# A change to a kernel

A Trainium2 kernel in raw Bass. Each change is traced through the code before it is run; then its result is given, and at the end why.

## The inputs

From the reference program:

~~~python
D_MODEL = 1024
BATCH = 1
SEQ = 256
DEPTH = 1
HEAD_DIM = 64
N_BRANCHES = 4
BRANCH_WIDTH = D_MODEL // 4
A_HEADS = BRANCH_WIDTH // HEAD_DIM
A_PATTERNS = ((128, 1), (512, 4), (2048, 16))
A_BLOCK = 128
B_HEADS = BRANCH_WIDTH // HEAD_DIM
B_LATENT = D_MODEL // 16
IDX_HEADS = 8
IDX_DIM = 32
TOPK_MAX = 256
TOPK_DIV = 4
Q_BLOCK = 128
C_HEADS = 4
C_KEY_DIM = 32
C_VAL_DIM = BRANCH_WIDTH // C_HEADS
C_GATE_RANK = 16
C_GATE_TAU = 16.0
C_CHUNK = 64
D_HEADS = 4
D_HEAD_SIZE = BRANCH_WIDTH // D_HEADS
D_DECAY_RANK = 16
D_ICLR_RANK = 16
D_GATE_RANK = 32
D_GN_EPS = 64e-5
D_IN_WIDTH = 3 * BRANCH_WIDTH + D_DECAY_RANK + D_ICLR_RANK + D_GATE_RANK
RPB_BUCKETS = 32
RPB_MAX_DIST = 2048
RPB_HEADS = A_HEADS + B_HEADS
MOE_GROUPS = 4
MOE_PER_GROUP = 8
MOE_EXPERTS = MOE_GROUPS * MOE_PER_GROUP
MOE_TOPK = 2
MOE_HIDDEN = 256
DN_ALPHA = (2 * DEPTH) ** 0.25
DN_BETA = (8 * DEPTH) ** -0.25
LN_EPS = 1e-5
IN_WIDTH = sum(w for _, w in IN_SPLITS)
DEPTH_2 = 2
GRID_W = 64
def setup_inputs(seed=0):
    out = dict(first_inputs(seed))
    for name, value in second_inputs(seed + 1).items():
        if name != "x":
            out[name + "_2"] = value
    return out
def setup_inputs(seed=0):
    import zlib
    import numpy as np
    out = dict(_drawn_inputs(seed))
    spreads = {}
    factors = {'b_kv_gain': 5.534,
     'c_a_up': 2.863,
     'c_norm_gain': 4.887,
     'd_w2': 4.626,
     'd_a0': 6.289,
     'd_k_k': 8.0,
     'd_k_a': 4.491,
     'd_gn_w': 6.473,
     'd_gn_b': 8.0,
     'ln_b': 3.063,
     'router_g_bias': 8.0,
     'router_e_bias': 7.97,
     'ctx_2': 5.646,
     'l0_q_gain_2': 8.0,
     'l0_k_gain_2': 8.0,
     'l0_rpb_2': 8.0,
     'l0_ln1_b_2': 2.796,
     'l0_conv_b_2': 8.0,
     'l0_ln2_b_2': 2.796,
     'l1_cq_gain_2': 8.0,
     'l1_ckv_gain_2': 8.0,
     'l1_w_uq_2': 5.625,
     'l1_ln1_b_2': 2.926,
     'l1_conv_b_2': 36.273,
     'l1_ln2_b_2': 2.868}
    for name, (base, spread) in spreads.items():
        noise = np.random.default_rng([zlib.crc32(name.encode()), seed]).standard_normal(out[name].shape)
        drawn = base * np.exp(spread * noise) if base else spread * noise
        out[name] = __import__('jax').numpy.asarray(drawn.astype(out[name].dtype))
    for name, factor in factors.items():
        out[name] = (out[name] * factor).astype(out[name].dtype)
    return out
~~~

## The kernel

This version passes the check below. Parts that the changes do not touch are left out, as marked.

~~~python
import math
from contextlib import ExitStack
import numpy as np
import concourse.bass as bass
from concourse import mybir
F32 = mybir.dt.float32
F32R = mybir.dt.float32r
ALU = mybir.AluOpType
ACT = mybir.ActivationFunctionType
AX = mybir.AxisListType
P = 128
D = 1024
KC = D // P
S = 256
NBANK = 8
RING = 6
# ... lines 17 to 23 stand in the diff
TAKEN = -3e38
ALPHA1 = 2.0 ** 0.25
ALPHA2 = 4.0 ** 0.25
# ... lines 27 to 29 left out
ADA = 6 * D
# ... lines 31 to 45 left out
def stream_plan():
    order = [("in", 26), ("ada0", ADA // 128), ("ada1", ADA // 128), ("merge", 40), ("out", 8)]
# ... lines 48 to 51 left out
    first, at = {}, 0
    for name, n in order:
        first[name] = at
# ... lines 55 to 63 stand in the diff
    for e in range(EXPERTS):
        tiles += [("gate", e), ("up", e)]
        if e:
            tiles.append(("down", e - 1))
    return tiles + [("down", EXPERTS - 1)]
def columns(items):
    at, out = 0, {}
    for name, n in items:
        out[name] = (at, n)
        at += n
    return out, at
# ... lines 75 to 89 left out
def build(nc, wall, consts, params, xin, ctxin, rpb_pad, out, upto=99):
    first, n_tiles, stage_tiles = stream_plan()
    split_order = [first[st] + n for st in SPLIT for n in range(stage_tiles[st])]
    split_at = {t: i for i, t in enumerate(split_order)}
    whole_at = {t: i for i, t in enumerate(t for t in range(n_tiles) if t not in split_at)}
    moe0 = first["moe"]
    split0 = split_at[moe0]
    def run_end(t):
        while t < n_tiles and (t in split_at) == ((t - 1) in split_at or t == 0):
            t += 1
        return t
    with ExitStack() as ctx:
        def sb(name, shape, dtype=F32):
            return ctx.enter_context(nc.sbuf_tensor(name, shape, dtype))
# ... lines 104 to 111 left out
        w_hi = sb("w_hi", [P, SPLIT_RING, TILE], F32R)
        w_lo = sb("w_lo", [P, SPLIT_RING, TILE], F32R)
# ... lines 114 to 129 left out
        ps = [ctx.enter_context(nc.psum_tensor(f"bank{b}", [P, 512], F32))[:, :] for b in range(NBANK)]
# ... lines 131 to 136 left out
        class Arena:
            def __init__(self, region, size, start=0, region_f32r=None):
                self.region, self.size, self.at, self.region_f32r = region, size, start, region_f32r
            def take_f32r(self, *shape):
                return self.take(*shape, region=self.region_f32r)
            def take(self, *shape, region=None):
                n = int(np.prod(shape))
                a = (self.region if region is None else region)[:, self.at:self.at + n]
                self.at += n
                assert self.at <= self.size, (self.at, self.size)
# ... lines 147 to 175 left out
        att1_L = bA.take(3, S)
        att1_P = bA.take(NP, S)
        att1_PT = bA.take(NP, 2, P)
# ... lines 179 to 244 left out
        att2_P = aP.take(NP, 512)
        att2_PT = aP.take(NP, 4, P)
# ... lines 247 to 261 left out
        cq_hi, cq_lo = [ARR[:, a3.at + o:a3.at + o + 6 * S].rearrange("p (k t) -> p k t", k=6) for o in (0, 6 * S)]
# ... lines 263 to 271 left out
        scr_ada = nc.dram_tensor("ada_results", [2, 4, ADA], F32, kind="Internal").ap()
        scr_gate = nc.dram_tensor("gate_rows", [EXPERTS, S], F32, kind="Internal").ap()
        bank_ready = [sem(f"bank_ready{b}") for b in range(NBANK)]
        bank_free = [sem(f"bank_free{b}") for b in range(NBANK)]
# ... lines 276 to 282 left out
        att1, att2, att3 = [], [], []
        for br, (fq, fk, fv) in enumerate(((F["aq"], F["ak"], av), (F["bq"], None, vb))):
            for h in range(4):
                r = slice(64 * (h % 2), 64 * (h % 2) + 64)
                for i in range(2):
                    k = fk[r, h // 2, :] if br == 0 else F["ckv"][r, 0, :]
                    att1.append(spec(fq[r, h // 2, i * P:(i + 1) * P], k,
                                     [fv[:, t, h * 64:(h + 1) * 64] for t in range(2)],
                                     ysT[r, br, h // 2, i * P:(i + 1) * P], bias=bias1[:, 4 * br + h, i, :]))
        for h in range(16):
            r = slice(64 * (h % 2), 64 * (h % 2) + 64)
            for i in range(4):
# ... lines 295 to 301 left out
                if i < 2:
                    b = na_bias[:, h - 8, i, :] if h >= 8 else None
                    att2.append(spec(q[:, i * P:(i + 1) * P], kk, [V0[:, t, v0:v0 + 64] for t in range(4)], y, b, 512))
                else:
                    att2.append(spec(q[:, i * P:(i + 1) * P], kk[:, S:2 * S],
                                     [V0[:, t, v0:v0 + 64] for t in (2, 3)], y, None, S))
        for h in range(16):
            for i in range(2):
                att3.append(spec(q1[0:96, h, i * P:(i + 1) * P], kT1[0:96, h % 2, :],
# ... lines 311 to 313 left out
        def att_order(st, n):
            for i in range(n + NP):
                if st == "att3" and i % 2 == 0 and i < n:
                    yield ("kT", i // 2)
                if i < n:
                    yield (st, "S", i)
                if 0 <= i - NP + 1 < n:
# ... lines 321 to 327 stand in the diff
            return KC * "abcdef".index(which)
        FAM1 = ["N", "A", "GRB", "GAK", "GRK", "Vt", "Bt", "Kt"]
        FAM2 = ["D2", "D2t", "Z1", "W1", "D4", "D4t", "Z2", "W2", "D8", "D8t", "Z3", "W3", "Pm", "Pt", "P2t", "Y1", "T"]
        plan = []
        def add(*names):
            plan.extend(names)
        add(*[("in", b) for b in range(11)], "ckvms")
        add(*[("in", b) for b in range(11, 16)], "vb")
# ... lines 336 to 347 stand in the diff
            for what in ("X", "U", "Yc", "M"):
                if what == "M" and c == NCH - 1:
                    continue
# ... lines 351 to 356 left out
        add(("rt", 0), ("rt", 1), "BANK4", "gateT")
        plan.append("MOE")
        add(("mean", "b"), ("var", "b"))
        L0_ORDER = [("l0in", m) for m in range(7)] + [("qms", m) for m in range(5)] \
# ... lines 361 to 367 stand in the diff
                add(("l0g", j), ("l0v", j))
            add(*[("l0down", half, m) for m in range(KC)])
        add(("mean", "d"), ("var", "d"))
# ... lines 371 to 377 stand in the diff
                add(("l1g", j), ("l1v", j))
            add(*[("l1down", half, m) for m in range(KC)])
# ... lines 380 to 386 stand in the diff
                continue
# ... lines 388 to 404 stand in the diff
        def bank(eng, name):
            b, use = job[name]
            eng.wait_ge(bank_ready[b], use)
            return ps[b]
        def evacuated(eng, name):
            b, use = job[name]
            eng.wait_ge(bank_free[b], use)
        def frees(ins, name):
            ins.then_inc(bank_free[job[name][0]], 1)
# ... lines 414 to 417 left out
        def _(sp):
# ... lines 419 to 423 left out
            while t < n_tiles:
                old = t - RING
                place = split_at if old in split_at else whole_at
                freed = w_split if old in split_at else w_free
# ... lines 428 to 436 left out
                while t < end:
# ... lines 438 to 445 left out
        def _(gp_):
# ... lines 447 to 456 left out
            for l in range(2):
                for g in range(ADA // 512):
                    evacuated(gp_, ("ada", l, g // 2, g % 2))
# ... lines 460 to 463 left out
                for part, mat in enumerate((ada_mat, ada_mat_lo)):
# ... lines 465 to 481 left out
        @block.tensor
        def _(pe):
# ... lines 484 to 490 stand in the diff
                if use > 1:
                    pe.wait_ge(bank_free[b], use - 1)
                return ps[b]
# ... lines 494 to 496 left out
            def note(ins, done):
                if done is not None:
                    ins.then_inc(bank_ready[job[done][0]], 1)
                elif state["pending"] is not None:
                    ins.then_inc(*state["pending"])
                    state["pending"] = None
            def release():
                if state["held"]:
                    free = w_used if state["tile"] in split_at else w_free
                    more = 0
                    if state["pending"] is not None:
                        assert state["pending"][0] is free
                        more = state["pending"][1]
                    state["pending"] = (free, state["held"] + more)
                    state["held"] = 0
            def tile(stage, n):
                t = first[stage] + n
                if t != state["tile"]:
                    if state["tile"] is not None:
                        assert t == state["tile"] + 1, (stage, n, state)
                        release()
                    if t in split_at:
                        pe.wait_ge(w_split, split_at[t] + 1)
                    else:
                        pe.wait_ge(w_ready[t % RING], 16 * (t // RING + 1))
                    state["tile"], state["held"] = t, 1
                if t in split_at:
                    return w_hi[:, split_at[t] % SPLIT_RING, :], w_lo[:, split_at[t] % SPLIT_RING, :]
                return ring[:, t % RING, :]
            def hold(stage, n0, n):
                ws = [tile(stage, n0)]
                for q in range(1, n):
                    t = first[stage] + n0 + q
# ... lines 530 to 532 left out
                state["tile"], state["held"] = first[stage] + n0 + n - 1, n
                return ws
            def held_last():
                pe.wait_ge(w_ready[state["tile"] % RING], 16 * (state["tile"] // RING + 1))
            def split_sum(o, a, b_, start, stop, done=None, **kw):
                for n, (l, r) in enumerate(((a[0], b_[1]), (a[1], b_[0]), (a[0], b_[0]))):
                    ins = nc.tensor.matmul(o, l, r, start=start and n == 0, stop=stop and n == 2, **kw)
                    if n == 2 and done is not None:
# ... lines 541 to 546 left out
            def split_linear(name, stage, n0, nk, x, o, each=None):
                for k in range(nk):
                    if each is not None:
                        pe.wait_ge(each[0], each[1] + k + 1)
                    w = tile(stage, (n0 + k) // BLOCKS)
                    split_product(o, w, (n0 + k) % BLOCKS, x[0][:, k, :],
                                  x[1][k] if isinstance(x[1], list) else x[1][:, k, :], k == 0, k == nk - 1,
                                  bank_ready[job[name][0]] if k == nk - 1 else None)
            def wblk(stage, n):
                return tile(stage, n // BLOCKS)[:, (n % BLOCKS) * P:(n % BLOCKS + 1) * P]
            def linear(name, stage, n0, nk, x, o=None, done=True):
                b = open_(name) if o is None else o
                for k in range(nk):
                    mm(b, wblk(stage, n0 + k), x(k), k == 0, k == nk - 1, name if done and k == nk - 1 else None)
# ... lines 561 to 572 stand in the diff
                        for k in range(2):
                            mm(b[0:64, :], ukv[2 + k][:, h * 64:h * 64 + 64],
                               ckv1[:, k, :], k == 0, k == 1, item if k == 1 else None)
                        if h == 15:
                            release()
                        continue
                    _, what, i = item
                    s = specs[i]
                    b = open_(item)
                    nk = s["nk"]
                    if what == "S":
                        before(i)
                        mm(b[:, 0:nk], s["q"], s["k"], done=item)
                    elif what == "T":
                        pe.wait_ge(sem("att_probs"), before_[st] + i + 1)
                        Pb = att1_P if st == "att1" else att2_P
                        for t in range(nk // P):
                            transpose(b[:, t * P:(t + 1) * P], Pb[:, i % NP, t * P:(t + 1) * P], ident,
                                      item if t == nk // P - 1 else None)
                    else:
                        evacuated(pe, (st, "T", i))
                        PT = att1_PT if st == "att1" else att2_PT
                        r0 = 64 * (s["o"].start_partition() // 64)
                        for t in range(nk // P):
                            mm(b[r0:r0 + 64, 0:P], s["v"][t], PT[:, i % NP, t, :], t == 0, t == nk // P - 1,
                               item if t == nk // P - 1 else None)
# ... lines 599 to 607 left out
            for n, name in enumerate(IN_BLOCKS):
# ... lines 609 to 620 left out
                if name == "iw":
                    b = open_(("in", n))
                    w = tile("in", n)
                    for t in range(2):
                        ts = slice(t * P, (t + 1) * P)
                        for k in range(KC):
                            cs = slice(k * P, k * P + 8)
                            split_sum(b[:, t * 8:(t + 1) * 8], (x_hi[:, k, ts], x_lo[k][:, ts]), (w[0][:, cs], w[1][:, cs]),
                                      k == 0, k == KC - 1,
                                      bank_ready[job[("in", n)][0]] if t == 1 and k == KC - 1 else None)
                elif name in ("cv0", "av0"):
                    bs = [open_(("in", n + t)) for t in range(2)]
                    for k in range(KC):
                        w = tile("in", n + k // 4)
                        cs = slice((k % 4) * S, (k % 4 + 1) * S)
                        for t in range(2):
                            ts = slice(t * P, (t + 1) * P)
                            split_sum(bs[t][:, 0:S], (x_hi[:, k, ts], x_lo[k][:, ts]), (w[0][:, cs], w[1][:, cs]),
                                      k == 0, k == KC - 1, bank_ready[job[("in", n + t)][0]] if k == KC - 1 else None)
# ... lines 640 to 644 left out
            for i in range(2):
                for q in range(4):
                    b = open_(("ix", i, q))
                    r = slice(32 * q, 32 * q + 32)
                    for m in range(2):
# ... lines 650 to 677 stand in the diff
                for m in range(2):
                    mm(b[:, m * S:(m + 1) * S], p_("lora")[r0:r0 + k, m * P:(m + 1) * P], small_act[r0:r0 + k, :],
                       done=name if m else None)
            b = open_("ca")
            mm(b[:, 0:S], p_("lora")[R_C:R_C + 16, 0:P], small_act[R_C:R_C + 16, :], done="ca",
               tile_position=(96, 0))
# ... lines 684 to 691 stand in the diff
            pe.wait_ge(sem("c_feat"), 1)
            for t in range(2):
                transpose(b[:, t * P:(t + 1) * P], C["kd"][:, t * P:(t + 1) * P], ident, "ckd" if t else None)
# ... lines 695 to 728 left out
            b = open_("kkn")
            pe.wait_ge(sem("d_kk_sq"), 1)
            mm(b, c_("blockones"), DD["t"].rearrange("p a b -> p (a b)"), done="kkn")
# ... lines 732 to 769 left out
            for c in range(NCH):
                def per_pair(what, terms):
                    for p in range(2):
                        b = open_((what, c, p))
                        r = slice(64 * p, 64 * p + 64)
                        for m in range(2):
                            ts = terms(r, m)
                            for n, (l, r_) in enumerate(ts):
# ... lines 778 to 838 left out
            def split_tile(n, r=None, last=False):
                i = split0 + n
                pe.wait_ge(w_split, i + 1 if r is None else r * 12 + (i + 1))
# ... lines 842 to 863 left out
            for bb in range(2):
                pe.wait_ge(bank_free[bb], moe_uses[bb])
# ... lines 866 to 870 left out
            for bb in range(2, NBANK):
                pe.wait_ge(bank_free[bb], moe_uses[bb])
# ... lines 873 to 915 left out
            bs = [open_(("l0vals", t)) for t in range(4)]
# ... lines 917 to 934 left out
            def ffn(l, n):
                x = in_split(n)
                u = [u_hi[:, :, 0:n], u_lo[:, :, 0:n]]
                for half, part in enumerate("AB"):
                    chunks = range(UP_A) if half == 0 else range(UP_A, FF)
                    for j in chunks:
                        for q, nm in enumerate((f"l{l}g", f"l{l}v")):
# ... lines 942 to 968 left out
            for m in range(8):
                b = open_(("uq", m))
                for q in range(2):
                    for k in range(6):
# ... lines 973 to 975 left out
                        split_product(b[:, q * S:(q + 1) * S], tile("l1uq", n // BLOCKS), n % BLOCKS, cq_hi[:, k, :],
                                      cq_lo[:, k, :], k == 0, k == 5,
                                      bank_ready[job[("uq", m)][0]] if q and k == 5 else None)
# ... lines 979 to 984 left out
            ukv = hold("l1ukv", 0, 4)
            for hf in range(2):
                for t in range(4):
                    b = open_(("v1", t, hf))
                    for k in range(2):
                        mm(b, ckv1[:, k, t * P:(t + 1) * P],
                           ukv[k][:, hf * 512:(hf + 1) * 512], k == 0, k == 1,
# ... lines 992 to 1000 left out
            attention("att3", att3, before3, ukv)
# ... lines 1002 to 1009 left out
        def _(act):
            seq = [0]
            chain = sem("act_seq")
            def step(ins, name=None):
                if name is None:
# ... lines 1015 to 1026 left out
            fed = [0]
            def feed(stage, n):
                t = first[stage] + n
                upto_ = split_at[min(t + SPLIT_RING, run_end(t + 1 if t >= 0 else 1)) - 1] + 1
                for i in range(fed[0], upto_):
                    t = split_order[i]
                    act.wait_ge(w_ready[t % RING], 16 * (t // RING + 1))
                    if i >= SPLIT_RING:
# ... lines 1035 to 1045 stand in the diff
                        act.wait_ge(sem("att_negmax"), before_[st] + i + 1)
                        if i >= NP:
                            b, use = job[(st, "T", i - NP)]
                            act.wait_ge(bank_ready[b], use)
                        den = SV[:, 8 + i % 4:9 + i % 4]
                        nm = SV[:, i % 4:i % 4 + 1]
                        if s["bias"] is not None:
                            tell(f(Pb[:, i % NP, 0:nk], L[:, i % 3, 0:nk], ACT.Exp, bias=nm, accum_out=den), "att_exp")
                        else:
                            ins = f(Pb[:, i % NP, 0:nk], bank(act, (st, "S", i))[:, 0:nk], ACT.Exp, bias=nm,
                                    accum_out=den)
                            frees(ins, (st, "S", i))
                    j = i - NP + 1
                    if 0 <= j < n:
                        nk = specs[j]["nk"]
                        if j >= NP:
                            b, use = job[(st, "O", j - NP)]
                            act.wait_ge(bank_ready[b], use)
                        b = bank(act, (st, "T", j))
                        frees(f(PT[:, j % NP, 0:nk // P, :], b[:, 0:nk].rearrange("p (a b) -> p a b", b=P), ACT.Copy),
                              (st, "T", j))
            def layer_norm(which, n, gname, bname, dst, then=None):
# ... lines 1068 to 1073 left out
                for k in range(KC):
# ... lines 1075 to 1077 left out
                    if then is not None and k >= 2:
                        then(k - 2)
                if then is not None:
                    then(KC - 2)
                    then(KC - 1)
            def h_high(n, which):
                z, _ = ln_bufs(n)
# ... lines 1085 to 1091 left out
            for m in range(2):
                for nm in ("iq", "bq", "cg", "aq", "ak"):
                    dst[f"{nm}{m}"] = F[nm][:, m, :]
                for q, nm in enumerate(("dr", "dk", "dv")):
# ... lines 1096 to 1105 left out
            for n, name in enumerate(IN_BLOCKS):
# ... lines 1107 to 1140 left out
            def ada_rows_out(t):
                for q in range(2):
                    name = ("ada", t // (ADA // 1024), t % (ADA // 1024), q)
                    n = 2 * t + q
# ... lines 1145 to 1157 stand in the diff
                    ins = f(DZ[name[1]][:, m, :], b[:, m * S:(m + 1) * S], ACT.Sigmoid,
                            bias=p_("d_w0" if name == "dw" else "d_a0")[:, m:m + 1])
                    if m:
# ... lines 1161 to 1170 stand in the diff
            step(f(C["ab"], C["zb"], ACT.Abs))
            step(f(C["ab"], C["ab"], ACT.Exp, scale=-1.0))
            tell(f(C["ln"], C["ab"], ACT.Ln, bias=1.0), "c_softplus")
# ... lines 1174 to 1196 left out
            tell(f(DD["e1"], bank(act, "kkn").rearrange("p (a b) -> p a b", a=2), ACT.Sqrt), "d_kk_norm")
            frees(f(DD["e2"][:, 0, 0:1], DD["cum"][:, 0, 0:1], ACT.Copy), "kkn") if False else None
# ... lines 1199 to 1208 left out
            for fam in FAM2:
                if fam[0] in "ZW" or fam in ("Y1", "T"):
                    continue
# ... lines 1212 to 1250 left out
            def highs(c, n, r=None):
                for i in range(c, c + n):
                    need = 16 * ((moe0 + i) // RING + 1)
                    act.wait_ge(w_ready[(moe0 + i) % RING], need if r is None else r * (16 * 12 // RING) + need)
                    q = split0 + i
                    if q >= SPLIT_RING:
                        act.wait_ge(w_used, q - SPLIT_RING + 1 if r is None else r * 12 + (q - SPLIT_RING + 1))
                    f(w_hi[:, q % SPLIT_RING, :], ring[:, (moe0 + i) % RING, :], ACT.Copy).then_inc(w_high, 1)
# ... lines 1259 to 1355 left out
            def ffn(l, n):
# ... lines 1357 to 1361 left out
                for half, part in enumerate("AB"):
                    chunks = range(UP_A) if half == 0 else range(UP_A, FF)
                    for j in chunks:
# ... lines 1365 to 1372 left out
                        while done <= j - 2:
# ... lines 1374 to 1379 left out
                    while done < (half + 1) * HF:
# ... lines 1381 to 1415 left out
            attention("att3", att3, att2_P, att2_PT, None)
            y_high("att3", 4, yT1, y1_hi)
# ... lines 1418 to 1423 left out
        def _(dve):
# ... lines 1425 to 1428 left out
            fed = [0]
            def low(i, t, r_need):
                dve.wait_ge(w_high, r_need)
                V.tensor_tensor(w_lo[:, i % SPLIT_RING, :], ring[:, t % RING, :],
                                w_hi[:, i % SPLIT_RING, :].bitcast(F32), ALU.subtract).then_inc(w_split, 1)
            def feed(stage, n):
                t = first[stage] + n
                upto_ = split_at[min(t + SPLIT_RING, run_end(t + 1 if t >= 0 else 1)) - 1] + 1
                for i in range(fed[0], upto_):
                    low(i, split_order[i], i + 1)
                fed[0] = max(fed[0], upto_)
            def rest(o, x, high):
                return V.tensor_tensor(o, x, high.bitcast(F32), ALU.subtract)
            def step(ins, name=None):
                if name is None:
# ... lines 1444 to 1447 left out
                    counts[name] = counts.get(name, 0) + 1
                    ins.then_inc(sem(name), 1)
                    dve.wait_ge(sem(name), counts[name])
# ... lines 1451 to 1461 stand in the diff
                        if h >= 2:
                            dve.wait_ge(bank_ready[job[(st, "S", i - 3)][0]], job[(st, "S", i - 3)][1])
                        frees(V.tensor_copy(kT1[0:64, h % 2, :], b[0:64, :]), ("kT", h))
                    if i < n:
                        s = specs[i]
                        nk = s["nk"]
                        b = bank(dve, (st, "S", i))
                        nm = SV[:, i % 4:i % 4 + 1]
                        if s["bias"] is not None:
                            if i >= 3 and counts_exp(specs, i - 3):
                                dve.wait_ge(sem("att_exp"), exp_before[st] + counts_exp(specs, i - 3))
                            nb = s["bias"].shape[1]
                            ins = V.tensor_tensor(L[:, i % 3, 0:nb], b[:, 0:nb], s["bias"], ALU.add)
                            if nk > nb:
                                ins = V.tensor_copy(L[:, i % 3, nb:nk], b[:, nb:nk])
                            frees(ins, (st, "S", i))
                            evacuated(dve, (st, "S", i))
                            tell(V.tensor_reduce(nm, L[:, i % 3, 0:nk], AX.X, ALU.max, negate=True), "att_negmax")
# ... lines 1480 to 1482 left out
                    if 0 <= j < n:
                        s = specs[j]
                        if s["bias"] is not None:
                            dve.wait_ge(sem("att_exp"), exp_before[st] + counts_exp(specs, j))
                        else:
                            evacuated(dve, (st, "S", j))
                        rd = SV[:, 12 + j % 4:13 + j % 4]
                        tell(V.reciprocal(rd, SV[:, 8 + j % 4:9 + j % 4]), "att_recip")
                    j = i - NP - 1
                    if 0 <= j < n:
                        o = specs[j]["o"]
                        r0 = 64 * (o.start_partition() // 64)
                        frees(V.tensor_copy(o, bank(dve, (st, "O", j))[r0:r0 + 64, 0:P]), (st, "O", j))
                    j = i - 1
                    if 0 <= j < n:
                        s = specs[j]
                        dve.wait_ge(sem("att_recip"), counts["att_recip"])
                        tell(V.tensor_scalar(Pb[:, j % NP, 0:s["nk"]], Pb[:, j % NP, 0:s["nk"]], rd, None, ALU.mult),
                             "att_probs")
            def counts_exp(specs, i):
                return sum(s["bias"] is not None for s in specs[:i + 1])
            def layer_norm(which, n, eps, then=None):
# ... lines 1505 to 1518 left out
                for k in range(KC):
                    tell(V.tensor_tensor(z[:, k, :], z[:, k, :], lnst[:, 2, 0:n], ALU.mult), "scaled")
                    if then is not None and k:
                        then(k - 1)
                if then is not None:
# ... lines 1524 to 1578 left out
            for k in range(KEEP // 8):
                for i in range(2):
                    tell(V.max(top8[:, i, :], work[:, i, k % 2, :]), "top8")
                feed("ada0", 2 * k - 1)
# ... lines 1583 to 1586 left out
                feed("ada0", 2 * k)
                dve.wait_ge(sem("replaced"), 2 * k + 2)
            for i in range(2):
                step(V.tensor_scalar(selm[:, i, :], work[:, i, 0, :], -2e38, NEG, ALU.is_gt, ALU.mult))
            feed("ada0", 2 * (KEEP // 8))
# ... lines 1592 to 1600 stand in the diff
            step(V.tensor_scalar(C["zb"], c_z, p_("c_a_bias"), None, ALU.add), "c_zb")
            dve.wait_ge(sem("c_softplus"), 1)
            step(V.scalar_tensor_tensor(C["la"], C["zb"], 0.0, C["ln"], ALU.min, ALU.subtract))
# ... lines 1604 to 1642 left out
            evacuated(dve, "dw")
            evacuated(dve, "da")
            evacuated(dve, "dg")
# ... lines 1646 to 1663 left out
            frees(V.tensor_tensor(DD["kk"], DD["kk"], DD["e1"], ALU.mult), "kkn")
            evacuated(dve, "kkn")
# ... lines 1666 to 1690 left out
            for fam in FAM2:
                add_to = "Z" if fam[0] == "Z" else "W" if fam[0] == "W" else {"Y1": "Z", "T": "Y1"}.get(fam)
                for p in range(2):
                    r = slice(64 * p, 64 * p + 64)
                    if add_to is None and p == 1:
# ... lines 1696 to 1765 left out
            z, _ = ln_bufs(S)
# ... lines 1767 to 1890 left out
            def modulate(l, q, n, which):
                before = KC * (2 * l + q)
                hi, lo = in_split(n)
                zz, _ = ln_bufs(n)
                def chunk(k):
# ... lines 1896 to 1902 left out
                    if k:
                        dve.wait_ge(sem("h_high"), before + k)
# ... lines 1905 to 1939 left out
            def y_low(y, hi, lo, before):
                for k in range(KC):
                    dve.wait_ge(sem("y_high"), before + k + 1)
                    tell(rest(lo[:, k, :], y[:, k, :], hi[:, k, :]), "y_split")
            def residual(name, n, stage=None):
                zz, _ = ln_bufs(n)
# ... lines 1946 to 2117 left out
def lay_out(v):
# ... lines 2119 to 2178 left out
    ukv = v["l1_w_ukv_2"].reshape(2, P, 16, 2, 64)
# ... lines 2180 to 2247 left out
~~~

## The check

Each version is built for the chip and then run in the instruction-level simulator with its race detector on. The run must end, and the outputs must be finite and agree with the reference within bounds. A version can fail by a data race, a semaphore race, a deadlock, NaN or inf, wrong values, a read of memory that it has not written, or a refusal by the build. The simulator fills memory that was never written with NaN and refuses most reads of bytes that still belong to an earlier tile.

## Change 1, to the kernel above

~~~diff
--- before.py
+++ after.py
@@ -17,7 +17,7 @@
 SPLIT_RING = 3
 BLOCKS = 8
 TILE = BLOCKS * P
-NP = 3
+NP = 4
 NEG = -1e30
 HEAD_SCALE = 64 ** -0.5
 MLA_SCALE = 96 ** -0.5
@@ -55,9 +55,6 @@
         at += n
     return first, at, dict(order)
 SPLIT = ("in", "ada0", "ada1", "merge", "out", "moe", "l0in", "l0out", "l0upA", "l0downA", "l0upB", "l0downB", "l1in", "l1uq", "l1out", "l1upA", "l1downA", "l1upB", "l1downB")
-ADA_GROUPS = 2 * ADA // 1024
-ADA_FIRST = 7
-ADA_STEP = 2
 UP_A = HF + 1
 def moe_tiles():
     tiles = []
@@ -321,7 +318,6 @@
                     yield (st, "T", i - NP + 1)
                 if 0 <= i - NP < n:
                     yield (st, "O", i - NP)
-                yield "STEP"
         before_ = {"att1": 0, "att2": len(att1), "att3": len(att1) + len(att2)}
         exp_before = {"att1": 0, "att2": len(att1), "att3": len(att1) + 16}
         def nth(which):
@@ -336,12 +332,11 @@
         add(*[("in", b) for b in range(16, 26)])
         add("t5")
         add(*[("ix", i, b) for i in range(2) for b in range(4)])
-        ada_jobs = [("ada", l, g, q) for l in range(2) for g in range(ADA // 1024) for q in range(2)]
-        add(*ada_jobs[:2 * ADA_FIRST])
-        add("dw", "da", "dg", "ca", "SIX_BANKS")
-        add(*[item for item in att_order("att1", 16) if item != "STEP"])
+        add(*[("ada", l, g, q) for l in range(2) for g in range(ADA // 1024) for q in range(2)])
+        add("dw", "da", "dg", "ca")
+        add(*att_order("att1", 16))
         add("ckd", *[("catt", h) for h in range(4)], *[("cupd", c) for c in range(3)], *[("co", hp, q) for hp in range(2) for q in range(2)], "coms")
-        add("EIGHT_BANKS", "kkn")
+        add("kkn")
         for fam in FAM1 + FAM2:
             add((fam, 0), (fam, 1))
         for c in range(NCH):
@@ -361,7 +356,7 @@
             + [("l0in", m) for m in range(7, 13)] + [("rope0", m) for m in range(5)] \
             + [("l0in", 13)] + [("l0vals", t) for t in range(4)]
         add(*L0_ORDER)
-        add(*[item for item in att_order("att2", 64) if item != "STEP"])
+        add(*att_order("att2", 64))
         add(*[("l0out", m) for m in range(KC)], ("mean", "c"), ("var", "c"))
         for half, chunks in enumerate((range(UP_A), range(UP_A, FF))):
             for j in chunks:
@@ -371,7 +366,7 @@
         add(*[("l1in", m) for m in range(9)], "cqms", "ckvms1")
         add("krope", *[("uq", m) for m in range(8)], *[("qrope", m) for m in range(8)])
         add(*[("v1", t, hf) for hf in range(2) for t in range(4)])
-        add(*[item for item in att_order("att3", 32) if item != "STEP"])
+        add(*att_order("att3", 32))
         add(*[("l1out", m) for m in range(KC)], ("mean", "e"), ("var", "e"))
         for half, chunks in enumerate((range(UP_A), range(UP_A, FF))):
             for j in chunks:
@@ -380,7 +375,6 @@
         add(("mean", "f"), ("var", "f"))
         job, at, uses = {}, 0, [0] * NBANK
         moe_uses = None
-        banks = NBANK
         for name in plan:
             if name == "MOE":
                 moe_uses = list(uses)
@@ -388,17 +382,7 @@
             if name == "BANK4":
                 at += -(at - 4) % NBANK
                 continue
-            if name == "SIX_BANKS":
-                banks = NBANK - 2
-                for n, ada_job in enumerate(ada_jobs[2 * ADA_FIRST:]):
-                    b = banks + n % 2
-                    uses[b] += 1
-                    job[ada_job] = (b, uses[b])
-                continue
-            if name == "EIGHT_BANKS":
-                banks = NBANK
-                continue
-            b = at % banks
+            b = at % NBANK
             uses[b] += 1
             job[name] = (b, uses[b])
             at += 1
@@ -484,7 +468,7 @@
             state = {"tile": None, "held": 1, "pending": None, "at": 0}
             def open_(name):
                 b, use = job[name]
-                while plan[state["at"]] in ("MOE", "BANK4", "SIX_BANKS", "EIGHT_BANKS"):
+                while plan[state["at"]] in ("MOE", "BANK4"):
                     state["at"] += 1
                 assert plan[state["at"]] == name, (plan[state["at"]], name)
                 state["at"] += 1
@@ -561,12 +545,8 @@
             def transpose(o, i, ident, done=None):
                 note(nc.tensor.transpose(o, i, ident), done)
             ident = c_("ident")
-            def attention(st, specs, before, ukv=None, between=None):
+            def attention(st, specs, before, ukv=None):
                 for item in att_order(st, len(specs)):
-                    if item == "STEP":
-                        if between is not None:
-                            between()
-                        continue
                     if item[0] == "kT":
                         h = item[1]
                         b = open_(item)
@@ -650,28 +630,16 @@
                         mm(b[:, m * S:(m + 1) * S], F["iq"][r, m, i * P:(i + 1) * P], F["ik"][r, 0, :],
                            done=("ix", i, q) if m else None)
             pe.wait_ge(sem("cond_split"), 1)
-            def ada_products():
-                for t in range(ADA_GROUPS):
-                    names = [("ada", t // (ADA // 1024), t % (ADA // 1024), q) for q in range(2)]
-                    if t < ADA_FIRST:
-                        bs = [open_(name) for name in names]
-                    else:
-                        bs = [ps[job[name][0]] for name in names]
-                        for name in names:
-                            pe.wait_ge(bank_free[job[name][0]], job[name][1] - 1)
+            for l in range(2):
+                for g in range(ADA // 1024):
+                    bs = [open_(("ada", l, g, q)) for q in range(2)]
                     for k in range(KC):
-                        w = tile("ada0", t * KC + k)
+                        w = tile(f"ada{l}", g * KC + k)
                         for q in range(2):
                             cs = slice(q * 512, (q + 1) * 512)
                             mm(bs[q], cond_st[:, k, :], w[1][:, cs], k == 0, False)
                             mm(bs[q], cond_st[:, k, :], w[0][:, cs], False, k == KC - 1,
-                               names[q] if k == KC - 1 else None)
-                        yield
-            ada_tiles = ada_products()
-            def ada(n):
-                for _ in range(n):
-                    next(ada_tiles, None)
-            ada(ADA_FIRST * KC)
+                               ("ada", l, g, q) if k == KC - 1 else None)
             pe.wait_ge(sem("small_act"), 4)
             for name, r0, k in (("dw", R_W, 16), ("da", R_A, 16), ("dg", R_G, 32)):
                 b = open_(name)
@@ -684,8 +652,7 @@
             for i in (24, 25):
                 evacuated(pe, ("in", i))
             evacuated(pe, "vb")
-            attention("att1", att1, lambda i: None, between=lambda: ada(ADA_STEP))
-            ada(ADA_GROUPS * KC)
+            attention("att1", att1, lambda i: None)
             if upto <= 1:
                 return
             b = open_("ckd")
@@ -1035,11 +1002,9 @@
                         act.wait_ge(w_used, i - SPLIT_RING + 1)
                     f(w_hi[:, i % SPLIT_RING, :], ring[:, t % RING, :], ACT.Copy).then_inc(w_high, 1)
                 fed[0] = max(fed[0], upto_)
-            def attention(st, specs, Pb, PT, L, between=None):
+            def attention(st, specs, Pb, PT, L):
                 n = len(specs)
                 for i in range(n + NP):
-                    if between is not None:
-                        between(i)
                     if i < n:
                         s = specs[i]
                         nk = s["nk"]
@@ -1145,13 +1110,12 @@
                     if n >= 4:
                         act.wait_ge(sem(f"ada_row_stored{n % 4}"), 16 * (n // 4))
                     frees(f(ada_rows[0:4, n % 4, :], bank(act, name)[0:4, :], ACT.Copy), name)
-            def ada(t):
-                for i in range(fed[0] - split_at[first["ada0"]], min(t + SPLIT_RING, ADA_GROUPS * KC)):
-                    if i >= KC and i % KC == 2 and i // KC != ADA_FIRST:
-                        ada_rows_out(i // KC - 1)
-                    feed("ada0", i - SPLIT_RING + 1)
-            ada(ADA_FIRST * KC - 1)
-            ada_rows_out(ADA_FIRST - 1)
+            for t in range(2 * (ADA // 1024)):
+                feed("ada0", t * KC + 3)
+                if t:
+                    ada_rows_out(t - 1)
+                feed("ada0", t * KC + KC - 1)
+            ada_rows_out(2 * (ADA // 1024) - 1)
             for name in ("dw", "da"):
                 b = bank(act, name)
                 for m in range(2):
@@ -1161,10 +1125,7 @@
                         frees(ins, name)
             frees(f(DZ["g"], bank(act, "dg").rearrange("p (a b) -> p a b", a=2), ACT.Copy), "dg")
             frees(f(c_z, bank(act, "ca")[:, 0:S], ACT.Copy), "ca")
-            attention("att1", att1, att1_P, att1_PT, att1_L,
-                      lambda i: ada(ADA_FIRST * KC + ADA_STEP * (i + 1) - SPLIT_RING))
-            ada(ADA_GROUPS * KC)
-            ada_rows_out(ADA_GROUPS - 1)
+            attention("att1", att1, att1_P, att1_PT, att1_L)
             if upto <= 1:
                 return
             act.wait_ge(sem("c_zb"), 1)
@@ -1451,11 +1412,9 @@
             def tell(ins, name):
                 counts[name] = counts.get(name, 0) + 1
                 ins.then_inc(sem(name), 1)
-            def attention(st, specs, Pb, L, between=None):
+            def attention(st, specs, Pb, L):
                 n = len(specs)
                 for i in range(n + NP + 1):
-                    if between is not None:
-                        between(i)
                     if st == "att3" and i % 2 == 0 and i < n:
                         h = i // 2
                         b = bank(dve, ("kT", h))
@@ -1592,9 +1551,8 @@
             dve.wait_ge(sem("bias1"), 32)
             for i in range(2):
                 step(V.tensor_tensor(bias1[:, 4:8, i, :], bias1[:, 4:8, i, :], bc(selm[:, i, :], 4), ALU.add))
-            feed("ada0", ADA_FIRST * KC - 1)
-            attention("att1", att1, att1_P, att1_L, lambda i: feed("ada0", ADA_FIRST * KC + ADA_STEP * (i + 1) - SPLIT_RING))
-            feed("ada0", ADA_GROUPS * KC - SPLIT_RING)
+            feed("ada1", stage_tiles["ada1"] - 1)
+            attention("att1", att1, att1_P, att1_L)
             if upto <= 1:
                 return
             evacuated(dve, "ca")
~~~

### Trace

Step 1. The diff, in order.
- `NP = 4`: depth of `att1_P`, `att1_PT`, `att2_P`, `att2_PT`, and the lag of T, O and O-copy in all attention loops.
- `ADA_GROUPS/FIRST/STEP` removed; `"STEP"` no longer yielded.
- Plan: all 24 `("ada", l, g, q)` jobs come before `dw`; the six-bank window and the two reserved banks go; `b = at % NBANK`.
- PE: `ada_products` becomes a plain loop over `ada0` and `ada1`; `between` goes.
- ACT: twelve trips of feed, rows out, feed; then `dw`, `da`, attention.
- DVE: `feed("ada1", stage_tiles["ada1"] - 1)` before attention.

Step 2. Plan against PE. The plan lists l, g, q; PE opens `open_(("ada", l, g, q)) for q in range(2)` in l, g order. The assertion in `open_` holds. ADA is 6144, so there are 6 groups of 8 tiles per layer, 48 tiles, which equals `ADA // 128`. `tile("ada1", 0)` is one past `tile("ada0", 47)`, so the tile assertion holds too.

Step 3. Do the bank uses deadlock in ada? The eight `ix` jobs take each bank once, then group t takes two. Group t reuses the banks of group t-4. ACT runs `feed("ada0", t*KC+3)`, then `ada_rows_out(t-1)`. At t=1 the feed reaches relative tile 13, which needs tiles up to 10 used. PE signals that with the first product of tile 11, and it opened group 1 on banks last used by `ix`. At t=5 it needs PE at tile 43, group 5, whose banks group 1 freed at t=2. At t=11, `feed(..., 95)` reaches tile 97 and needs tile 94 used, which the first product of tile 95 signals. No wait there looks forward.

Step 4. Do ACT and DVE feed the same count? For n=95 from `ada0`, or n=47 from `ada1`, t is the same tile, and `min(t + SPLIT_RING, run_end(...))` gives 98 relative tiles, two of them `merge`. DVE `low(i)` waits for `w_high` i+1, which ACT supplies before `dw`. `w_hi` and `w_lo` are their own tensors, and ACT waited `w_used` for the slot before raising `w_high`, so DVE's overwrite of `w_lo` is covered as well. Later feeds start from `fed[0]`, so the two early merge tiles are not fed twice. The earlier DVE feeds in the top-8 loop and the `bias1` wait keep their order.

Step 5. Row stores. ACT writes `ada_rows[..., n % 4]` with n = 2t+q after `ada_row_stored{n%4}` reaches 16*(n//4). The gpsimd loop waits `("ada", l, g // 2, g % 2)` with twelve g per layer, so n = 12l+g, the same sequence. The store lines themselves are left out and untouched.

Step 6. Banks after ada. `moe_uses` copies the new counts, and `BANK4` realigns `at` to 4 modulo 8, so the fixed MoE banks see the same alignment. `ckd` to `coms` gains two banks, so reuse there waits on older items than before. Names in the removed markers appear nowhere else in the printed lines.

Step 7. Attention, slots of `Pb`. PE at step i does S(i), T(i-3), O(i-4). ACT `exp(i)` writes `Pb[:, i % 4]` after `if i >= NP` waits T(i-4) ready. For i=4: slot 0, T(0) ready, and T(0) was issued in PE step 3. For i=15: slot 3, T(11). DVE's scaling of slot j precedes T(j) through `att_probs`. `PT[:, j % 4]` is rewritten after O(j-4) is ready; j=4 is ACT step 7, and O(0) is in PE step 4. Both sides use NP.

Step 8. The statistics still cycle by 4. Is `den` at `8 + i % 4` overwritten before the reciprocal reads it? Exp(4) writes column 8, last read by reciprocal(0). Exp(4) waits T(0) ready; T(0) waited `att_probs`; probs(0) was issued after `dve.wait_ge(sem("att_recip"), ...)`. The chain is exact with NP=4. `nm` column i%4: DVE writes nm(4) after it has waited on exp(0) for its own reciprocal. `rd` is written and read in DVE order, with a wait between. The line setting j before the reciprocal is left out; the use of `rd` for j = i-1 fits j = i-1 there.

Step 9. `L` keeps three slots. DVE at i waits `att_exp` for i-3 before writing `L[:, i % 3]`; exp(i-3) needs T(i-7), issued in PE step i-4. That closes without NP.

Step 10. Bank reuse in attention, eight items back, three items a step. S(i) needs T(i-6), freed at ACT step i-3. T(i-3) needs O(i-7), which DVE copies at its step i-2; that step needs S(i-2) and exp(i-3), both available. O(i-4) needs S(i-2), freed in step i-2. With `kT` in att3: `kT(i//2)` needs O(i-7), same as above; O(i-4) needs T(i-5), ACT step i-2. `kT1[h % 2]` waits S(i-3), the last reader of head h-2. The `before3` lines are left out. At the tail, i = n+3 issues O(n-1), ACT stops at n+3 having copied T(n-1) at n+2, and DVE copies O(n-1) at n+4, inside `range(n + NP + 1)`.

Step 11. Space. `att1_P` and `att1_PT` grow by 256 floats each, 2 KiB a partition together. `att2_P` and `att2_PT` grow by 512 each, 4 KiB together. `take` asserts `self.at <= self.size`, and the sizes of `bA` and `aP` are left out, so no total can be formed. `cq_hi, cq_lo` sit past `a3.at`; whether `aP` moves that point is also not printed. This is an open place, a refusal at build or an alias if it fails.

Step 12. Operands. The new ada loop uses the same products and types as before; no new kind of instruction appears. Pointer `bias=nm` and `accum_out=den` are unchanged.

Step 13. Weighing. No printed line gives a race or a cycle. The riskiest new access is exp(i) writing `den` in column `8 + i % 4` over the value of i-4, closed by the wait on `bank_ready` of T(i-4) together with `att_probs` and `att_recip`. The remaining risk is arena room for the extra slots, which would show as a build refusal. The forecast is a pass.

Verdict before the run: it passes the check (chance of passing: 74 in 100).

### Result

The version passed the check.

## Why change 1 passed

A near version deadlocked:

~~~text
DeadlockException: Deadlock detected!
simulate(): machine quiescent with 5 timeline(s) still parked — deadlock:
  Core 0: PE waits for ACT, ACT waits for DVE, DVE waits for PE.
  The program has branches, so an instruction said to be still to come may never run.
  Core 0: PE is stuck at I-1633 (EventSemaphore, just before kernel.py:495): bank_free6 (Sem114) is 7 and must be >= 8. ACT I-11611 (Activation, kernel.py:1147) would add 1, but comes 5 instructions after I-11604, where ACT is stuck; 82 more instructions would add to it.
[cut]
~~~

From that version to this one (the hunks that bear on the fault; 7 others are left out):

~~~diff
--- before.py
+++ after.py
@@ -56,7 +56,4 @@
     return first, at, dict(order)
 SPLIT = ("in", "ada0", "ada1", "merge", "out", "moe", "l0in", "l0out", "l0upA", "l0downA", "l0upB", "l0downB", "l1in", "l1uq", "l1out", "l1upA", "l1downA", "l1upB", "l1downB")
-ADA_GROUPS = 2 * ADA // 1024
-ADA_FIRST = 10
-ADA_STEP = 1
 UP_A = HF + 1
 def moe_tiles():
@@ -322,5 +319,4 @@
                 if 0 <= i - NP < n:
                     yield (st, "O", i - NP)
-                yield "STEP"
         before_ = {"att1": 0, "att2": len(att1), "att3": len(att1) + len(att2)}
         exp_before = {"att1": 0, "att2": len(att1), "att3": len(att1) + 16}
@@ -337,10 +333,9 @@
         add("t5")
         add(*[("ix", i, b) for i in range(2) for b in range(4)])
-        ada_jobs = [("ada", l, g, q) for l in range(2) for g in range(ADA // 1024) for q in range(2)]
-        add(*ada_jobs[:2 * ADA_FIRST])
-        add("dw", "da", "dg", "ca", "SIX_BANKS")
-        add(*[item for item in att_order("att1", 16) if item != "STEP"])
+        add(*[("ada", l, g, q) for l in range(2) for g in range(ADA // 1024) for q in range(2)])
+        add("dw", "da", "dg", "ca")
+        add(*att_order("att1", 16))
         add("ckd", *[("catt", h) for h in range(4)], *[("cupd", c) for c in range(3)], *[("co", hp, q) for hp in range(2) for q in range(2)], "coms")
-        add("EIGHT_BANKS", "kkn")
+        add("kkn")
         for fam in FAM1 + FAM2:
             add((fam, 0), (fam, 1))
@@ -389,15 +383,5 @@
                 at += -(at - 4) % NBANK
                 continue
-            if name == "SIX_BANKS":
-                banks = NBANK - 2
-                for n, ada_job in enumerate(ada_jobs[2 * ADA_FIRST:]):
-                    b = banks + n % 2
-                    uses[b] += 1
-                    job[ada_job] = (b, uses[b])
-                continue
-            if name == "EIGHT_BANKS":
-                banks = NBANK
-                continue
-            b = at % banks
+            b = at % NBANK
             uses[b] += 1
             job[name] = (b, uses[b])
@@ -562,10 +546,6 @@
                 note(nc.tensor.transpose(o, i, ident), done)
             ident = c_("ident")
-            def attention(st, specs, before, ukv=None, between=None):
+            def attention(st, specs, before, ukv=None):
                 for item in att_order(st, len(specs)):
-                    if item == "STEP":
-                        if between is not None:
-                            between()
-                        continue
                     if item[0] == "kT":
                         h = item[1]
@@ -651,26 +631,14 @@
                            done=("ix", i, q) if m else None)
             pe.wait_ge(sem("cond_split"), 1)
-            def ada_products():
-                for t in range(ADA_GROUPS):
-                    names = [("ada", t // (ADA // 1024), t % (ADA // 1024), q) for q in range(2)]
-                    if t < ADA_FIRST:
-                        bs = [open_(name) for name in names]
-                    else:
-                        bs = [ps[job[name][0]] for name in names]
-                        for name in names:
-                            pe.wait_ge(bank_free[job[name][0]], job[name][1] - 1)
+            for l in range(2):
+                for g in range(ADA // 1024):
+                    bs = [open_(("ada", l, g, q)) for q in range(2)]
                     for k in range(KC):
-                        w = tile("ada0", t * KC + k)
+                        w = tile(f"ada{l}", g * KC + k)
                         for q in range(2):
                             cs = slice(q * 512, (q + 1) * 512)
                             mm(bs[q], cond_st[:, k, :], w[1][:, cs], k == 0, False)
                             mm(bs[q], cond_st[:, k, :], w[0][:, cs], False, k == KC - 1,
-                               names[q] if k == KC - 1 else None)
-                        yield
-            ada_tiles = ada_products()
-            def ada(n):
-                for _ in range(n):
-                    next(ada_tiles, None)
-            ada(ADA_FIRST * KC)
+                               ("ada", l, g, q) if k == KC - 1 else None)
             pe.wait_ge(sem("small_act"), 4)
             for name, r0, k in (("dw", R_W, 16), ("da", R_A, 16), ("dg", R_G, 32)):
@@ -685,6 +653,5 @@
                 evacuated(pe, ("in", i))
             evacuated(pe, "vb")
-            attention("att1", att1, lambda i: None, between=lambda: ada(ADA_STEP))
-            ada(ADA_GROUPS * KC)
+            attention("att1", att1, lambda i: None)
             if upto <= 1:
                 return
@@ -1036,9 +1003,7 @@
                     f(w_hi[:, i % SPLIT_RING, :], ring[:, t % RING, :], ACT.Copy).then_inc(w_high, 1)
                 fed[0] = max(fed[0], upto_)
-            def attention(st, specs, Pb, PT, L, between=None):
+            def attention(st, specs, Pb, PT, L):
                 n = len(specs)
                 for i in range(n + NP):
-                    if between is not None:
-                        between(i)
                     if i < n:
                         s = specs[i]
@@ -1146,11 +1111,10 @@
                         act.wait_ge(sem(f"ada_row_stored{n % 4}"), 16 * (n // 4))
                     frees(f(ada_rows[0:4, n % 4, :], bank(act, name)[0:4, :], ACT.Copy), name)
-            def ada(t):
-                for i in range(fed[0] - split_at[first["ada0"]], min(t + SPLIT_RING, ADA_GROUPS * KC)):
-                    if i >= KC and i % KC == 2 and i // KC != ADA_FIRST:
-                        ada_rows_out(i // KC - 1)
-                    feed("ada0", i - SPLIT_RING + 1)
-            ada(ADA_FIRST * KC - 1)
-            ada_rows_out(ADA_FIRST - 1)
+            for t in range(2 * (ADA // 1024)):
+                feed("ada0", t * KC + 3)
+                if t:
+                    ada_rows_out(t - 1)
+                feed("ada0", t * KC + KC - 1)
+            ada_rows_out(2 * (ADA // 1024) - 1)
             for name in ("dw", "da"):
                 b = bank(act, name)
@@ -1162,8 +1126,5 @@
             frees(f(DZ["g"], bank(act, "dg").rearrange("p (a b) -> p a b", a=2), ACT.Copy), "dg")
             frees(f(c_z, bank(act, "ca")[:, 0:S], ACT.Copy), "ca")
-            attention("att1", att1, att1_P, att1_PT, att1_L,
-                      lambda i: ada(ADA_FIRST * KC + ADA_STEP * (i + 1) - SPLIT_RING))
-            ada(ADA_GROUPS * KC)
-            ada_rows_out(ADA_GROUPS - 1)
+            attention("att1", att1, att1_P, att1_PT, att1_L)
             if upto <= 1:
                 return
~~~

The easiest place to break was the handshake over PSUM banks between the ada products and their row copies. PE now runs all twelve groups before `attention("att1", ...)`. ACT runs `ada_rows_out(t - 1)` after `feed("ada0", t * KC + 3)`, also before attention. Group t reuses the banks of group t-4, so no ada wait depends on an attention step.

The near version had `ADA_FIRST = 10`, `ADA_STEP = 1` and only banks 6 and 7 for groups 10 and 11. PE reaches tile 88, the start of group 11, at the end of attention step 8, and waits for group 10's copy: `bank_free6 (Sem114) is 7 and must be >= 8`. ACT makes that copy at tile 90 (`i % KC == 2`). Its range ends at 81+i, so tile 90 comes at the start of ACT step 10. Before that, ACT likely waits for `att_negmax` of item 9, DVE for S(9), and S(9) stands after PE's wait. That is the printed cycle.

The old passing pair, 7 and 2, held: PE reaches tile 64 after step 4, and ACT copies group 7 at the start of step 5. The rule comes from the code.

On a chip. No chip run of this version is shown, and a pass in the simulator leaves that open.

The trace in hindsight. The forecast was right. Step 3 decided it, by ordering the feeds, row copies and bank reuse of the ada groups; Steps 7, 8 and 10 closed the depth of four.

Recounted: T(0) in PE step 3, O(0) in step 4, DVE's last copy at n+4, 98 relative tiles with two of `merge`.
Step 8 rested on a left-out line for the reciprocal's j, and Step 11 on unprinted arena sizes. The pass settles both for this build: the four slots fit, and no overlap showed. The trace did not say that an interleaving like the removed one can deadlock with other values of `ADA_FIRST` and `ADA_STEP`, as the near run shows for 10 and 1.

To carry over. When matmul groups on reserved PSUM banks are interleaved with a pipelined attention loop, compute for each group boundary the PE step that waits on `bank_free` and the ACT step that frees it; ACT's step must be reachable from items PE issued before its wait.
